# A change to a kernel

A Trainium2 kernel in raw Bass for eight cores. Each change is traced through the code before it is run; then its result is given, and at the end why.

## The inputs

From the reference program:

~~~python
D_MODEL = 1024
BATCH = 1
SEQ = 1024
DEPTH = 1
CONV_CH = D_MODEL
CONV_WIDTH = 31
HEAD_DIM = 128
HEADS_PER_GROUP = 4
ATTN_GROUPS = ((128, 1), (512, 4), (2048, 16))
N_GROUPS = len(ATTN_GROUPS)
N_ATTN_HEADS = HEADS_PER_GROUP * N_GROUPS
ATTN_WIDTH = N_ATTN_HEADS * HEAD_DIM
ATTN_OUT_WIDTH = HEADS_PER_GROUP * HEAD_DIM
BLOCK = 128
D_FF = 2816
EPS = 1e-6
IN_WIDTH = 2 * CONV_CH + 3 * ATTN_WIDTH + 2 * D_MODEL
kernel_name = "hybrid_conformer_dilated_attn_block"
_drawn_inputs = setup_inputs
def setup_inputs(seed: int = 0) -> dict:
    key = jax.random.key(seed)
    ks = jax.random.split(key, 24)
    def w(k, shape, fan_in):
        return jax.random.normal(k, shape, jnp.float32) * (fan_in ** -0.5)
    def gain(k, shape):
        return 1.0 + 0.02 * jax.random.normal(k, shape, jnp.float32)
    def small(k, shape):
        return 0.02 * jax.random.normal(k, shape, jnp.float32)
    Lr = DEPTH
    return {
        "x": jax.random.normal(ks[0], (BATCH, SEQ, D_MODEL), jnp.float32),
        "ffn1_norm": gain(ks[1], (Lr, D_MODEL)),
        "ffn1_w_gate": w(ks[2], (Lr, D_MODEL, D_FF), D_MODEL),
        "ffn1_w_up": w(ks[3], (Lr, D_MODEL, D_FF), D_MODEL),
        "ffn1_w_down": w(ks[4], (Lr, D_FF, D_MODEL), D_FF),
        "mix_norm": gain(ks[5], (Lr, D_MODEL)),
        "w_in": w(ks[6], (Lr, D_MODEL, IN_WIDTH), D_MODEL),
        "conv_dw_kernel": w(ks[7], (Lr, CONV_WIDTH, CONV_CH), CONV_WIDTH),
        "conv_dw_bias": small(ks[8], (Lr, CONV_CH)),
        "conv_ln_gain": gain(ks[9], (Lr, CONV_CH)),
        "conv_ln_bias": small(ks[10], (Lr, CONV_CH)),
        "conv_w_out": w(ks[11], (Lr, CONV_CH, D_MODEL), CONV_CH),
        "attn_w_out": w(ks[12], (Lr, ATTN_OUT_WIDTH, D_MODEL), ATTN_OUT_WIDTH),
        "w_o": w(ks[13], (Lr, D_MODEL, D_MODEL), D_MODEL),
        "ffn2_norm": gain(ks[14], (Lr, D_MODEL)),
        "ffn2_w_gate": w(ks[15], (Lr, D_MODEL, D_FF), D_MODEL),
        "ffn2_w_up": w(ks[16], (Lr, D_MODEL, D_FF), D_MODEL),
        "ffn2_w_down": w(ks[17], (Lr, D_FF, D_MODEL), D_FF),
        "final_norm": gain(ks[18], (D_MODEL,)),
    }
def setup_inputs(seed=0):
    import zlib
    import numpy as np
    out = dict(_drawn_inputs(seed))
    spreads = {}
    factors = {'ffn1_norm': 6.014,
     'mix_norm': 6.257,
     'conv_dw_bias': 34.26,
     'conv_ln_gain': 172.755,
     'conv_ln_bias': 177.68,
     'ffn2_norm': 28.902,
     'final_norm': 24.284}
    for name, (base, spread) in spreads.items():
        noise = np.random.default_rng([zlib.crc32(name.encode()), seed]).standard_normal(out[name].shape)
        drawn = base * np.exp(spread * noise) if base else spread * noise
        out[name] = __import__('jax').numpy.asarray(drawn.astype(out[name].dtype))
    for name, factor in factors.items():
        out[name] = (out[name] * factor).astype(out[name].dtype)
    return out
~~~

## The kernel

This version passes the check below. Parts that the changes do not touch are left out, as marked.

~~~python
from contextlib import ExitStack
import numpy as np
import concourse.bass as bass
from concourse import mybir
F32 = mybir.dt.float32
F32R = mybir.dt.float32r
ALU = mybir.AluOpType
ACT = mybir.ActivationFunctionType
AXX = mybir.AxisListType.X
CORES = 8
P = 128
SEQ = 1024
# ... lines 13 to 107 left out
S_CONV = _take(KT)
# ... lines 109 to 117 left out
SLAB = 1024
N_RAW = 3
N_W = RING // 2
EXTRA_FROM = ((S_V[0][3] + N_W) // 2 + N_RAW, (S_GATES + 6 + N_W) // 2 + N_RAW + 2, (S_GATES + 13 + N_W) // 2 + N_RAW + 5,
              (S_CONV + N_W) // 2 + N_RAW + 7, (S_WO + N_W) // 2 + N_RAW + 8)
# ... lines 123 to 143 left out
C_IDENT, C_MEAN = 0, P
# ... lines 145 to 175 left out
def build_block(nc, first_in, x_in, w_slabs, taps_in, consts, slopes_in, dists, final_gain, out):
    with ExitStack() as ctx:
# ... lines 178 to 186 left out
        ident = const[:, C_IDENT:C_IDENT + P]
# ... lines 188 to 238 left out
            vec = x_and_norms[:, 0:N_VEC]
            x_t = x_and_norms[:, N_VEC:].rearrange("p (k t) -> p k t", k=KT)
            first_load = x_and_norms[:, 0:N_VEC + TOKENS]
            f_hi = alloc("f_hi", [P, max(CHUNKS), TOKENS], F32R, ffn1)
            f_lo = alloc("f_lo", [P, max(CHUNKS), TOKENS], F32R, ffn1)
            squares2 = alloc("squares2", [P, 2, TOKENS], F32, ffn1)
            gbuf, hid = squares2[:, 0], squares2[:, 1]
            acc = alloc("acc", [P, TOKENS], F32, ffn1)
            half_sum = acc[:, :].rearrange("p (h t) -> p h t", h=2)
        with ExitStack() as mixer:
            alloc("norms_place", [P, N_LINE], F32, mixer)
            with ExitStack() as convolution:
                z = alloc("z", [P, KT, 2, CONV_EACH], F32, convolution)
            with ExitStack() as squares:
                y_square = alloc("y_square", [P, KT, P], F32, squares)
            alloc("z_place", [P, KT, 2, CONV_EACH], F32, mixer)
            with ExitStack() as gating:
                u_gate = alloc("u_gate", [P, 2, 2 * CONV_EACH], F32, gating)
                u_val = alloc("u_val", [P, 2, 2 * CONV_EACH], F32, gating)
            with ExitStack() as queries:
                q_tok = alloc("q_tok", [P, 2, SLOTS * P], F32, queries)
            scores_even = alloc("scores_even", [P, KEYS], F32, mixer)
            y_pairs = alloc("y_pairs", [P, 4, P], F32, mixer)
            s_buf = (scores_even, scores_odd)
            ln_rstd = alloc("ln_rstd", [P, P], F32, mixer)
            k_t = [alloc(f"k_t{g}", [P, SLOTS, BLOCKS[g] * P], F32, mixer) for g in range(GROUPS)]
            q_t = [alloc(f"q_t{g}", [P, SLOTS, P], F32, mixer) for g in range(GROUPS)]
            own_hi = alloc("own_hi", [P, KT, P], F32R, mixer)
            own_lo = alloc("own_lo", [P, KT, P], F32R, mixer)
        with ExitStack() as last:
            alloc("norms_kept", [P, N_LINE], F32, last)
            mix_a = alloc("mix_a", [P, D_MODEL], F32, last)
            x2 = mix_a
            mix = alloc("mix", [P, D_MODEL], F32, last)
            g2 = mix[:, :].rearrange("p (a b) -> p a b", a=2)
            m_hi = alloc("m_hi", [P, KT, P], F32R, last)
            sq_row = alloc("sq_row", [P, 512], F32, last)
            alloc("ln_place", [P, KT * 2 * CONV_EACH + KEYS + 5 * P - 3 * D_MODEL - 512], F32, last)
            key_raw = alloc("key_raw", [P, 3, 2 * SLAB], F32, last)
            m_lo = alloc("m_lo", [P, KT, P], F32R, last)
            h2_hi = alloc("h2_hi", [P, KT, P], F32R, last)
            h2_lo = alloc("h2_lo", [P, KT, P], F32R, last)
        ps = ctx.enter_context(nc.psum_tensor("ps", [P, 8, 512], F32))
        def pair(b):
            return ps[:, b % 8:b % 8 + 2, 0:PART]
        def part_bank(b):
            return ps[:, b % 8, 0:PART]
        def bank(n):
            return ps[:, (n + BANK_FROM) % 8, :]
        def parts(ap):
            return ap.rearrange("p (h t) -> p h t", h=2)
        def conv_columns(ap):
            return ap[:, NEAR:TOKENS].rearrange("p (s j) -> p s j", s=2)[:, :, CONV_FROM:NEAR_EACH]
        def two(ap):
# ... lines 293 to 298 stand in the diff
        LN_BANK = 4
        U_BANK = ((4, 5), (6, 7))
        VALUE_BANKS = ((4, 5, 6), (6, 2, 3), (0, 1, 2, 3))
        GATE_BANKS, YA_BANKS = (5, 6), (0, 1)
        YC_BANK, TURN_BANK, WO_BANK = (5, 6, 7, 2), (3, 4, 3, 4), (0, 1, 5, 6)
        HIDDEN_BANKS, DOWN_BANKS = ((7, 2), (0, 1)), (5, 6)
        LAST_BANKS = (7, 0, 1)
        slab_loaded = [sem(f"slab_loaded{i}") for i in range(N_SLOTS)]
        first_landed = [sem(f"first_landed{i}") for i in range(3)]
        taps_loaded, first_added = sem("taps_loaded"), sem("first_added")
        load_landed = [sem(f"load_landed{i}") for i in range(2)]
        granule_rounded, granule_split, granule_used = sem("granule_rounded"), sem("granule_split"), sem("granule_used")
        sums_made, product_ready = sem("sums_made"), sem("product_ready")
        p1_kept, u2_made, u3_made, c22_made, t5_made, c21_made, first_gate, w_made = (
            sem("p1_kept"), sem("u2_made"), sem("u3_made"), sem("c22_made"), sem("t5_made"), sem("c21_made"), sem("first_gate"),
            sem("w_made"))
        first_act, second_act = sem("first_act"), sem("second_act")
        normed, t1_made, t3_made, t2_made, t4_made = (
            sem("normed"), sem("t1_made"), sem("t3_made"), sem("t2_made"), sem("t4_made"))
        form_rounded, form_ready = sem("form_rounded"), sem("form_ready")
        slab_rounded, slab_split, slab_used = sem("slab_rounded"), sem("slab_split"), sem("slab_used")
        const_loaded, slopes_loaded = sem("const_loaded"), sem("slopes_loaded")
        dist_loaded, gain_loaded = sem("dist_loaded"), sem("gain_loaded")
        eps_made, table_loaded, zeros_made = sem("eps_made"), sem("table_loaded"), sem("zeros_made")
        x_loaded = [sem(f"x_loaded{d}") for d in range(KT)]
        prep_rounded, prep_ready = sem("prep_rounded"), sem("prep_ready")
        squared, square_added = sem("squared"), sem("square_added")
        mean_ready, rooted, rstd_ready = sem("mean_ready"), sem("rooted"), sem("rstd_ready")
        gate_ready, gate_scaled, gate_act, gate_weighted = (
            sem("gate_ready"), sem("gate_scaled"), sem("gate_act"), sem("gate_weighted"))
        up_ready, hid_made, f_rounded, f_ready = sem("up_ready"), sem("hid_made"), sem("f_rounded"), sem("f_ready")
        down_ready, down_added = sem("down_ready"), sem("down_added")
        x_turned, x_own_made = sem("x_turned"), sem("x_own_made")
        u_ready, u_scaled, u_gated, z_made = sem("u_ready"), sem("u_scaled"), sem("u_gated"), sem("z_made")
        conv_step = sem("conv_step")
        v_ready, v_made, k_ready, k_made = sem("v_ready"), sem("v_made"), sem("k_ready"), sem("k_made")
        own_made = sem("own_made")
        q_ready, q_made, q_turned, q_t_made = sem("q_ready"), sem("q_made"), sem("q_turned"), sem("q_t_made")
        y_mean_ready, y_centred, y_squared = sem("y_mean_ready"), sem("y_centred"), sem("y_squared")
        pairs_added, squares_added, y_summed = sem("pairs_added"), sem("squares_added"), sem("y_summed")
        y_var_ready, y_rooted, y_inverted, y_scaled = (
            sem("y_var_ready"), sem("y_rooted"), sem("y_inverted"), sem("y_scaled"))
        y_biased, y_act, n_rounded, n_ready = sem("y_biased"), sem("y_act"), sem("n_rounded"), sem("n_ready")
        gates_ready, gates_kept, half_made = sem("gates_ready"), sem("gates_kept"), sem("half_made")
        scores_ready, biased, max_made, max_negated = (
            sem("scores_ready"), sem("biased"), sem("max_made"), sem("max_negated"))
        exp_made, denom_inverted, p_ready = sem("exp_made"), sem("denom_inverted"), sem("p_ready")
        p_turned, p_t_made = sem("p_turned"), sem("p_t_made")
        o_ready, a_rounded, a_ready = sem("o_ready"), sem("a_rounded"), sem("a_ready")
        yc_ready, yc_gated, ya_ready, ya_gated, mixed = (
            sem("yc_ready"), sem("yc_gated"), sem("ya_ready"), sem("ya_gated"), sem("mixed"))
        m_turned, m_rounded, m_ready = sem("m_turned"), sem("m_rounded"), sem("m_ready")
        wo_ready, x2_made, x2_turned, h2_rounded, h2_ready = (
            sem("wo_ready"), sem("x2_made"), sem("x2_turned"), sem("h2_rounded"), sem("h2_ready"))
        row_squared, row_summed, row_rooted, row_inverted = (
            sem("row_squared"), sem("row_summed"), sem("row_rooted"), sem("row_inverted"))
        root_table, token_made = sem("root_table"), sem("token_made")
        gate2_ready, gate2_act, up2_ready, f2_made = (
            sem("gate2_ready"), sem("gate2_act"), sem("up2_ready"), sem("f2_made"))
        f2_turned, f2_rounded, f2_ready = sem("f2_turned"), sem("f2_rounded"), sem("f2_ready")
        down2_ready, most_added, x3_made, gained, out_stored = (
            sem("down2_ready"), sem("most_added"), sem("x3_made"), sem("gained"), sem("out_stored"))
# ... lines 361 to 487 left out
        def _(pe):
# ... lines 489 to 492 left out
            def weights(s, cols):
                return ring_slab(w_hi, s)[:, cols], ring_slab(w_lo, s)[:, cols]
            def cols(k, width=P):
                return slice(k * width, (k + 1) * width)
# ... lines 497 to 504 left out
            def both_parts(b, g, k, moving, start, stop):
                hi, lo = w_hi[:, g % RING, cols(k)], w_lo[:, g % RING, cols(k)]
                m_hi, m_lo = moving
                dst = [pair(b)[:, h] for h in range(2)]
                part = [cols(h, PART) for h in range(2)]
# ... lines 510 to 517 left out
            def statistics(n, dst):
                pe.wait_ge(const_loaded, 16)
                pe.wait_ge(square_added if n else first_added, KT)
                for h in range(2):
                    end = pe.matmul(dst(h), mean_ones, acc[:, cols(h, PART)], start=True, stop=True)
# ... lines 523 to 526 left out
            for k in range(KT):
# ... lines 528 to 530 left out
                for part, start in ((w_hi, k == 0), (w_lo, False)):
                    for w in range(2):
                        for h in range(2):
                            pe.matmul(pair(B_TILE[0] + 2 * w)[:, h], part[:, g, cols(2 * w + k % 2)],
                                      h_hi[:, k, cols(h, PART)], start=start, stop=False)
                pe.wait_ge(prep_ready, k + 1)
                for w, done in enumerate((gate_ready, up_ready)):
                    for h in range(2):
                        end = pe.matmul(pair(B_TILE[0] + 2 * w)[:, h], w_hi[:, g, cols(2 * w + k % 2)],
                                        h_lo[:, k, cols(h, PART)], start=False, stop=k == KT - 1)
# ... lines 541 to 555 left out
            def product(dst, g, n, start, stop):
# ... lines 557 to 559 left out
                for k in range(4):
                    hi, lo = w_hi[:, g % RING, cols(k)], w_lo[:, g % RING, cols(k)]
# ... lines 562 to 611 left out
            def value_slab(g, j, banks):
                s = S_V[g][j]
                pe.wait_ge(slab_split, s + 1)
                for kk in range(2):
# ... lines 616 to 618 left out
                    for b in range(BLOCKS[g]):
                        t = VALUE_COLUMNS[g][b]
                        first, end = products(bank(banks[b]), (h_hi[:, k, t], h_lo[:, k, t]),
                                              weights(s, cols(kk, 512)), k == 0, k == KT - 1)
# ... lines 623 to 630 left out
            statistics(1, lambda h: bank(4 + h)[:, 0:PART]).then_inc(mean_ready, 1)
            for d in range(KT):
                end = pe.transpose(bank(6 + d // 4)[:, cols(d % 4)], x_t[:, d, OWN:OWN + P], ident)
            end.then_inc(x_turned, 1)
            value_slab(2, 2, (0, 1, 2, 3))
            for i in range(KT):
                for w in range(2):
# ... lines 638 to 646 left out
                    for k in range(KT):
                        first, end = products(two(bank(b)[:, 0:2 * CONV_EACH]), weights(s, cols(k)),
# ... lines 649 to 662 left out
            def queries(g):
                wait_unit(Q_UNIT[g])
                for j in range(4):
                    s = S_Q[g] + j
                    pe.wait_ge(slab_split, s + 1)
                    for kk in range(2):
                        k = 2 * j + kk
                        first, end = products(bank(4 + Q_UNIT[g]), (own_hi[:, k], own_lo[:, k]),
                                              weights(s, cols(kk, 512)), k == 0, k == KT - 1)
# ... lines 672 to 674 left out
            def turn_queries(g):
                pe.wait_ge(q_made, g + 1)
                wait_unit(Q_T_UNIT[g])
                for m in range(SLOTS):
                    end = pe.transpose(bank(4 + Q_T_UNIT[g])[:, cols(m)], q_tok[:, g % 2, cols(m)], ident)
                end.then_inc(q_turned, 1)
            def key_head(g, m):
# ... lines 682 to 684 left out
                for k in range(KT):
                    first, end = products(bank(4 + n)[:, 0:hi - lo], weights(s, cols(k)),
# ... lines 687 to 701 left out
            def channel_mean(n, done):
                pe.wait_ge(y_summed, n)
                pe.matmul(bank(LN_BANK)[:, 0:P], mean_ones, ln_rstd[:, :], start=True, stop=True).then_inc(done, 1)
            def scores(m):
# ... lines 706 to 715 left out
                near, middle, far = (bank(b) for b in SCORE_BANKS[m])
                pe.matmul(near[:, 0:3 * P], q_t[0][:, m, :], k_t[0][:, m, :], start=True, stop=True).then_inc(scores_ready, 1)
                for c in range(2):
                    rows = cols(c, 2 * IN_CLASS)
# ... lines 720 to 722 left out
                for n, c in enumerate(CLASS_ORDER):
                    rows = cols(n, IN_CLASS)
                    end = pe.matmul(far[rows, 0:P], q_t[2][:, m, rows], k_t[2][:, m, c:4 * P:CLASSES], start=True, stop=True)
                end.then_inc(scores_ready, 1)
            def turn_weights(m):
# ... lines 728 to 731 left out
                for n in range(KEYS // P):
                    end = pe.transpose(bank(WEIGHT_BANKS[m][n // 4])[:, cols(n % 4)], s_buf[m % 2][:, cols(n)], ident)
                    if n % 4 == 3 or n == KEYS // P - 1:
                        end.then_inc(p_turned, 1)
            def attend(m):
                pe.wait_ge(v_made, sum(BLOCKS))
                pe.wait_ge(p_t_made, 2 * (m + 1))
                dst = bank(WEIGHT_BANKS[m][0])
                for b in range(3):
                    pe.matmul(dst[:, 0:P], v_tok[0][:, b, cols(m)], p_t[:, cols(b)], start=(b == 0), stop=False)
                for c in range(2):
                    rows = cols(c, 2 * IN_CLASS)
                    pe.matmul(dst[:, rows], v_tok[1][:, c, cols(m)], p_t[:, cols(3)][:, rows], start=False, stop=False)
                for n in range(CLASSES):
                    rows = cols(n, IN_CLASS)
                    pe.matmul(dst[:, rows], v_tok[2][:, n, cols(m)], p_t[:, cols(5)][:, rows], start=False, stop=False)
                pe.matmul(dst[:, 0:P], v_tok[1][:, 2, cols(m)], p_t[:, cols(4)], start=False, stop=True).then_inc(o_ready, 1)
            def rows_slab(s, left, banks, start, stop, done):
                pe.wait_ge(slab_split, s + 1)
                for h in range(2):
                    first, end = products(bank(banks[h]), left, weights(s, cols(h, 512)), start, stop)
# ... lines 753 to 759 left out
                        pe.wait_ge(gates_kept, 2)
                    else:
                        pe.wait_ge(v_made, sum(BLOCKS))
                for k in range(first, end):
                    rows_slab(S_GATES + w * KT + k, (own_hi[:, k], own_lo[:, k]), GATE_BANKS, k == 0, k == KT - 1, gates_ready)
            pe.wait_ge(k_made, SLOTS * GROUPS - 2)
            value_slab(1, 0, VALUE_BANKS[1])
            scores(0)
            value_slab(1, 1, VALUE_BANKS[1])
            value_slab(1, 2, VALUE_BANKS[1])
            scores(1)
            value_slab(1, 3, VALUE_BANKS[1])
            pe.wait_ge(v_made, BLOCKS[2] + 1)
            for j in range(4):
                value_slab(0, j, VALUE_BANKS[0])
            turn_weights(0)
            scores(2)
            gate_slabs(0, 0, 4)
            attend(0)
            turn_weights(1)
            gate_slabs(0, 4, 6)
            scores(3)
            channel_mean(1, y_mean_ready)
            gate_slabs(0, 6, 8)
            attend(1)
            turn_weights(2)
            gate_slabs(1, 0, 2)
            channel_mean(2, y_var_ready)
            attend(2)
            gate_slabs(1, 2, 3)
            turn_weights(3)
            gate_slabs(1, 3, 5)
            attend(3)
            gate_slabs(1, 5, 8)
            pe.wait_ge(p_t_made, 6)
            for k in range(SLOTS):
                pe.wait_ge(a_ready, k + 1)
                rows_slab(S_ATTN + k, (a_hi[:, k], a_lo[:, k]), YA_BANKS, k == 0, k == SLOTS - 1, ya_ready)
            def turn_mixed(j):
                pe.wait_ge(mixed, j + 1)
                if j >= 2:
                    pe.wait_ge(m_ready, j - 1)
                for i in range(2):
                    end = pe.transpose(quarter(TURN_BANK[j])[:, cols(i)], mix[:, cols(2 * j + i)], ident)
                end.then_inc(m_turned, 1)
            pe.wait_ge(n_ready, 1)
            pe.wait_ge(gates_kept, 4)
            for j in range(4):
                for half in range(2):
                    s = S_CONV + 2 * j + half
                    pe.wait_ge(slab_split, s + 1)
                    for i in range(4):
                        k = 4 * half + i
                        first, end = products(quarter(YC_BANK[j]), (n_hi[:, k], n_lo[:, k]), weights(s, cols(i, 256)),
# ... lines 814 to 828 stand in the diff
                s = S_WO + n
                if j == 2:
                    pe.wait_ge(yc_gated, 2)
                pe.wait_ge(slab_split, s + 1)
                for i in range(4):
                    k = 4 * half + i
                    if n == 2 and i == 0:
                        turn_mixed(3)
                    if j == 0 and k % 2 == 0:
                        pe.wait_ge(m_ready, k // 2 + 1)
                    first, end = products(quarter(WO_BANK[j]), (m_hi[:, k], m_lo[:, k]), weights(s, cols(i, 256)),
                                          k == 0, k == KT - 1)
                    if i == 0:
                        opened(s, first)
                if half:
                    end.then_inc(wo_ready, 1)
                if n in RESIDUAL_AFTER:
                    turn_residual(RESIDUAL_AFTER.index(n))
            def hidden_chunk(n):
                width, banks = FF2[n], HIDDEN_BANKS[n % 2]
                if n >= 2:
                    pe.wait_ge(f2_made, n - 1)
                per = SLAB // (2 * width)
                for k in range(KT):
                    s = S_UP2[n] + k // per
                    if k % per == 0:
                        pe.wait_ge(slab_split, s + 1)
                    if n == 0:
                        if k == 2:
                            turn_residual(3)
                        pe.wait_ge(h2_ready, k + 1)
                    elif k == (4 if n == 1 else 0):
                        turn_hidden(n - 1)
                    for w, done in enumerate((gate2_ready, up2_ready)):
                        at = k % per * 2 + w
                        first, end = products(bank(banks[w])[:, 0:width], (h2_hi[:, k], h2_lo[:, k]),
                                              weights(s, cols(at, width)), k == 0, k == KT - 1)
                        if at == 0:
                            opened(s, first)
                        if k == KT - 1:
                            end.then_inc(done, 1)
            def turn_hidden(n):
                pe.wait_ge(f2_made, n + 1)
                if n == 0:
                    pe.wait_ge(h2_ready, KT)
                if n >= 2:
                    pe.wait_ge(f2_ready, n - 1)
                for i in range(FF2[n] // P):
                    end = pe.transpose(bank(TURN_BANK[n % 2])[:, cols(i)], f2[:, n % 2, cols(i)], ident)
                end.then_inc(f2_turned, 1)
            def down_chunk(n):
                pe.wait_ge(f2_ready, n + 1)
                for i in range(FF2[n] // P):
                    f = 4 * n + i
# ... lines 883 to 886 left out
            def last_down_chunk(n):
                pe.wait_ge(f2_ready, n + 1)
                for b, (lo, hi) in zip(LAST_BANKS, LAST_PIECES):
                    for f in range(LAST_FEATURES, FT):
# ... lines 891 to 893 left out
                        _, end = products(bank(b)[:, 0:hi - lo], (f2_hi[:, f], f2_lo[:, f]), weights(s, slice(lo, hi)),
# ... lines 895 to 906 left out
        def _(act):
# ... lines 908 to 910 left out
            a.activation(row_rstd[:, 0:1], eps[:, :], ACT.Copy).then_inc(table_loaded, 1)
# ... lines 912 to 918 left out
            def split_to(g):
                while ops_done[0] < len(F_OPS) and F_OPS[ops_done[0]][2] < g:
# ... lines 921 to 931 left out
                    a.activation(ringed(w_hi, first, n, wide), staged(d, at, n, wide), ACT.Copy).then_inc(granule_rounded, n)
                    ops_done[0] += 1
            def split_until(n):
                split_to(G_END)
                for s in range(done[0], min(n, N_SLABS)):
# ... lines 937 to 942 left out
                    a.activation(ring_slab(w_hi, s), raw_slab(s), ACT.Copy).then_inc(slab_rounded, 1)
                    done[0] = s + 1
            def at_slab(s):
                split_until(s + N_W)
# ... lines 947 to 951 left out
            for d in range(KT):
# ... lines 953 to 955 left out
                a.activation(h_hi[:, d], x_t[:, d], ACT.Copy,
# ... lines 957 to 969 left out
            def round_form(n):
                a.activation(form_hi(n), form_temp(n), ACT.Copy).then_inc(form_rounded, 1)
            def round_hidden1(i):
                act.wait_ge(hid_made, i + 1)
                a.activation(f_hi[:, i - FIRST_TILE[chunk_of(i)]], hid, ACT.Copy).then_inc(f_rounded, 1)
# ... lines 975 to 1001 left out
            for c, n in enumerate(CHUNKS):
                for i in range(max(PLAIN, FIRST_TILE[c]), FIRST_TILE[c] + n):
# ... lines 1004 to 1011 left out
                    a.activation(gbuf[:, first_part], part_bank(B_TILE[i] + 1), ACT.Copy).then_inc(p1_kept, 1)
# ... lines 1013 to 1028 left out
            for h in range(2):
                a.activation(rstd[:, h * PART:(h + 1) * PART], bank(4 + h)[:, 0:PART], ACT.Sqrt,
                             bias=eps[:, :]).then_inc(rooted, 1)
            act.wait_ge(x_turned, 1)
            for h in range(2):
                a.activation(x_own[:, h * 512:(h + 1) * 512], bank(6 + h), ACT.Copy).then_inc(x_own_made, 1)
            def keep_values(g, n0):
                for b in range(BLOCKS[g]):
                    t = FIRST_BLOCK[g] + b
                    act.wait_ge(v_ready, n0 + b + 1)
                    a.activation(v_tok[g][:, b, :], bank(VALUE_BANKS[g][b]), ACT.Copy,
# ... lines 1040 to 1048 left out
            def keep_queries(g):
# ... lines 1050 to 1055 left out
                a.activation(q_tok[:, g % 2], bank(4 + Q_UNIT[g]), ACT.Copy,
                             scale=tok_rstd[:, OWN_BLOCK:OWN_BLOCK + 1]).then_inc(q_made, 1)
            def keep_turned_queries(g):
                act.wait_ge(q_turned, g + 1)
                turned = bank(4 + Q_T_UNIT[g]).rearrange("p (m t b c) -> p m t b c", m=SLOTS, b=2, c=2)
                sorted_q = q_t[g][:, :, :].rearrange("p m (c b t) -> p m t b c", b=2, c=2)
                for c in range(2):
                    a.activation(sorted_q[:, :, :, :, c], turned[:, :, :, :, c], ACT.Copy).then_inc(q_t_made, 1)
# ... lines 1064 to 1077 left out
            def normalise(m):
                act.wait_ge(denom_inverted, m + 1)
                a.activation(s_buf[m % 2][:, :], s_buf[m % 2][:, :], ACT.Copy,
                             scale=denom[:, m:m + 1]).then_inc(p_ready, 1)
            def keep_turned_weights(m):
                for n in range(2):
                    width = min(512, KEYS - 512 * n)
                    act.wait_ge(p_turned, 2 * m + n + 1)
                    a.activation(p_t[:, 512 * n:512 * n + width], bank(WEIGHT_BANKS[m][n])[:, 0:width],
                                 ACT.Copy).then_inc(p_t_made, 1)
            def round_output(m):
                act.wait_ge(o_ready, m + 1)
                a.activation(in_order(a_hi[:, m, :]), in_classes(bank(WEIGHT_BANKS[m][0])[:, 0:P]), ACT.Copy).then_inc(a_rounded, 1)
            at_slab(S_V[1][0])
            exponentials(0)
            at_slab(S_V[1][1])
            normalise(0)
            at_slab(S_V[1][3])
            keep_values(1, 4)
            exponentials(1)
            at_slab(S_V[0][0])
            normalise(1)
            at_slab(S_V[0][3])
            keep_values(0, 7)
            keep_turned_weights(0)
            at_slab(S_GATES + 3)
            round_output(0)
            exponentials(2)
            keep_turned_weights(1)
            at_slab(S_GATES + 5)
            normalise(2)
            at_slab(S_GATES + 7)
            def keep_gates(w):
                for h in range(2):
                    act.wait_ge(gates_ready, 2 * w + h + 1)
                    a.activation(gates[:, w, h * 512:(h + 1) * 512], bank(GATE_BANKS[h]), ACT.Tanh,
                                 scale=half_rstd[:, :]).then_inc(gates_kept, 1)
            act.wait_ge(half_made, 1)
            keep_gates(0)
            exponentials(3)
            round_output(1)
            keep_turned_weights(2)
            normalise(3)
            at_slab(S_GATES + 9)
            act.wait_ge(y_var_ready, 1)
            a.activation(ln_rstd[:, :], bank(LN_BANK)[:, 0:P], ACT.Sqrt, bias=eps[:, :]).then_inc(y_rooted, 1)
            round_output(2)
            at_slab(S_GATES + 10)
            keep_turned_weights(3)
            at_slab(S_GATES + 11)
            act.wait_ge(y_biased, KT)
            a.activation(y[:, :, :], y[:, :, :], ACT.Silu).then_inc(y_act, 1)
            at_slab(S_GATES + 12)
            round_output(3)
            at_slab(S_GATES + 13)
            act.wait_ge(y_act, 1)
            a.activation(n_hi[:, :, :], y[:, :, :], ACT.Copy).then_inc(n_rounded, 1)
            at_slab(S_GATES + 15)
# ... lines 1136 to 1142 stand in the diff
            def row_squares(n, i, lo, hi):
                if n or i:
                    act.wait_ge(row_squared, 2 * n + i)
                a.activation(sq_row[:, 0:hi - lo], x2[:, lo:hi], ACT.Square, accum_out=row_sq[:, n, i:i + 1]).then_inc(
                    row_squared, 1)
            def row_root(n):
                act.wait_ge(row_summed, n + 1)
                a.activation(row_rstd[:, n:n + 1], row_sq[:, n, 0:1], ACT.Sqrt, scale=1.0 / D_MODEL,
                             bias=eps[:, :]).then_inc(row_rooted, 1)
            for j in range(4):
                at_slab(S_WO + RESIDUAL_AFTER[j] if j < 3 else S_UP2[0] + 2)
                if j % 2:
                    act.wait_ge(x2_made, j + 1)
# ... lines 1156 to 1162 stand in the diff
            act.wait_ge(row_inverted, 1)
            def gate_hidden(n):
                act.wait_ge(gate2_ready, n + 1)
                if n >= 2:
                    act.wait_ge(f2_made, n - 1)
                a.activation(g2[:, n % 2, 0:FF2[n]], bank(HIDDEN_BANKS[n % 2][0])[:, 0:FF2[n]], ACT.Silu,
                             scale=row_rstd[:, 0:1]).then_inc(gate2_act, 1)
            def round_hidden(n):
                tiles = FF2[n] // P
                act.wait_ge(f2_turned, n + 1)
                a.activation(f2_hi[:, 4 * n:4 * n + tiles, :],
                             bank(TURN_BANK[n % 2])[:, 0:FF2[n]].rearrange("p (i t) -> p i t", i=tiles),
                             ACT.Copy).then_inc(f2_rounded, 1)
            gate_hidden(0)
            for n in range(1, len(FF2)):
                at_slab(S_UP2[n] + (4 if n == 1 else 0))
                round_hidden(n - 1)
                at_slab(S_UP2[n] + 8 * FF2[n] // 512 - (2 if n + 1 == len(FF2) else 1))
                gate_hidden(n)
                if n + 1 < len(FF2):
                    at_slab(S_DOWN2[n - 1] + FF2[n - 1] // P - 1)
            at_slab(N_SLABS)
            round_hidden(len(FF2) - 1)
            act.wait_ge(row_inverted, 1)
            a.activation(row_rstd[:, 1:2], eps[:, :], ACT.Sqrt).then_inc(root_table, 1)
            act.wait_ge(root_table, 1)
            for i, (lo, hi) in enumerate(LAST_PIECES):
                act.wait_ge(x3_made, i + 1)
                row_squares(1, i, lo, hi)
            row_root(1)
            act.wait_ge(gained, 1)
            act.wait_ge(row_inverted, 2)
            a.activation(mix[:, 0:FROM_ACT], mix[:, 0:FROM_ACT], ACT.Copy, scale=row_rstd[:, 1:2]).then_inc(final_made[0], 1)
            act.wait_ge(final_made[0], 1)
            act.dma_start(out[:, 0:FROM_ACT], mix[:, 0:FROM_ACT]).then_inc(out_stored, 16)
        @block.vector
        def _(dve):
            v = nc.vector
            v.memset(eps[:, :], EPS).then_inc(eps_made, 1)
            v.memset(gbuf[:, first_part], 0.0).then_inc(zeros_made, 1)
            done, ops_done = [0], [0]
            def split_to(g):
                while ops_done[0] < len(F_OPS) and F_OPS[ops_done[0]][2] < g:
                    d, at, first, n, wide = F_OPS[ops_done[0]]
                    dve.wait_ge(granule_rounded, first + n)
                    v.tensor_tensor(ringed(w_lo, first, n, wide), staged(d, at, n, wide),
                                    ringed(w_hi, first, n, wide).bitcast(F32), ALU.subtract).then_inc(granule_split, n)
                    ops_done[0] += 1
            def split_until(n):
                split_to(G_END)
                for s in range(done[0], min(n, N_SLABS)):
                    dve.wait_ge(slab_rounded, s + 1)
                    v.tensor_tensor(ring_slab(w_lo, s), raw_slab(s), ring_slab(w_hi, s).bitcast(F32),
                                    ALU.subtract).then_inc(slab_split, 1)
                    done[0] = s + 1
            def at_slab(s):
                split_until(s + N_W)
# ... lines 1220 to 1406 left out
            def token_factor(b):
                if b:
                    dve.wait_ge(token_made, b)
                v.scalar_tensor_tensor(ln_rstd[:, :], rstd[:, TOKEN_BLOCKS[b]], 1.0, ident, ALU.mult, ALU.mult,
# ... lines 1411 to 1444 left out
            for i in range(KT):
                at_slab(S_U + 2 * i)
                for w, dst in enumerate((u_gate, u_val)):
# ... lines 1448 to 1452 left out
                    v.tensor_tensor(two(dst[:, i % 2]), two(bank(U_BANK[i % 2][w])[:, 0:2 * CONV_EACH]),
# ... lines 1454 to 1462 left out
            def keep_keys(g, m):
                (lo, hi), n = SPAN[g], (2 - g) * SLOTS + m
                dve.wait_ge(k_ready, n + 1)
                v.tensor_tensor(k_t[g][:, m, :], bank(4 + K_UNIT + n)[:, 0:hi - lo], rstd[:, lo:hi],
# ... lines 1467 to 1479 left out
            def soften(m):
                for g in range(GROUPS):
# ... lines 1482 to 1484 left out
                    v.scalar_tensor_tensor(s_buf[m % 2][:, at], dist[:, at], slopes[:, n:n + 1],
                                           bank(SCORE_BANKS[m][g])[:, 0:SCORED[g]], ALU.mult,
# ... lines 1487 to 1494 left out
            def rest_of_output(m):
                dve.wait_ge(a_rounded, m + 1)
                v.tensor_tensor(in_order(a_lo[:, m, :]), in_classes(bank(WEIGHT_BANKS[m][0])[:, 0:P]),
# ... lines 1498 to 1508 left out
            conv_steps(10)
            at_slab(S_V[0][0])
            invert_sum(1)
            conv_steps(10)
            at_slab(S_V[0][1])
            conv_steps(10)
            at_slab(S_V[0][3])
            conv_steps(12)
            at_slab(S_GATES + 1)
            soften(2)
            at_slab(S_GATES + 3)
            rest_of_output(0)
            invert_sum(2)
            conv_steps(CONV_STEPS)
            at_slab(S_GATES + 5)
            soften(3)
            at_slab(S_GATES + 7)
            dve.wait_ge(y_mean_ready, 1)
            v.tensor_tensor(y[:, :, :], y[:, :, :], over_tiles(bank(LN_BANK)[:, 0:P]), ALU.subtract).then_inc(y_centred, 1)
            dve.wait_ge(y_centred, 1)
            v.tensor_tensor(y_square[:, :, :], y[:, :, :], y[:, :, :], ALU.mult).then_inc(y_squared, 1)
            dve.wait_ge(y_squared, 1)
            v.tensor_tensor(y_square[:, 0:4], y_square[:, 0:4], y_square[:, 4:8], ALU.add).then_inc(squares_added, 1)
            dve.wait_ge(squares_added, 1)
            v.tensor_tensor(y_square[:, 0:2], y_square[:, 0:2], y_square[:, 2:4], ALU.add).then_inc(squares_added, 1)
            dve.wait_ge(squares_added, 2)
            v.tensor_tensor(ln_rstd[:, :], y_square[:, 0], y_square[:, 1], ALU.add).then_inc(y_summed, 1)
            rest_of_output(1)
            invert_sum(3)
            at_slab(S_GATES + 9)
            dve.wait_ge(y_rooted, 1)
            v.reciprocal(ln_rstd[:, :], ln_rstd[:, :]).then_inc(y_inverted, 1)
            dve.wait_ge(y_inverted, 1)
            v.tensor_tensor(y[:, :, :], y[:, :, :], over_tiles(ln_rstd[:, :]), ALU.mult).then_inc(y_scaled, 1)
            dve.wait_ge(y_scaled, 1)
            for i in range(KT):
                v.tensor_scalar(y[:, i, :], y[:, i, :], vec[:, V_LNG + i:V_LNG + i + 1], vec[:, V_LNB + i:V_LNB + i + 1],
                                ALU.mult, ALU.add).then_inc(y_biased, 1)
            rest_of_output(2)
            at_slab(S_GATES + 12)
            rest_of_output(3)
            at_slab(S_GATES + 13)
            dve.wait_ge(n_rounded, 1)
            v.tensor_tensor(n_lo[:, :, :], y[:, :, :], n_hi[:, :, :].bitcast(F32), ALU.subtract).then_inc(n_ready, 1)
            at_slab(S_ATTN + 3)
            for h in range(2):
                at = slice(h * 512, (h + 1) * 512)
                dve.wait_ge(ya_ready, h + 1)
                dve.wait_ge(gates_kept, 2 + h + 1)
                v.scalar_tensor_tensor(mix_a[:, at], gates[:, 1, at], 1.0, bank(YA_BANKS[h]), ALU.add,
                                       ALU.mult).then_inc(ya_gated, 1)
            def rest_of_mixed(j):
                dve.wait_ge(m_rounded, j + 1)
                v.tensor_tensor(m_lo[:, 2 * j:2 * j + 2, :], quarter(TURN_BANK[j]).rearrange("p (i t) -> p i t", i=2),
# ... lines 1563 to 1568 stand in the diff
                v.scalar_tensor_tensor(mix[:, at], gates[:, 0, at], 1.0, quarter(YC_BANK[j]), ALU.add,
                                       ALU.mult).then_inc(yc_gated, 1)
# ... lines 1571 to 1584 stand in the diff
                at = slice(j * 256, (j + 1) * 256)
                dve.wait_ge(wo_ready, j + 1)
                v.scalar_tensor_tensor(x2[:, at], quarter(WO_BANK[j]), 0.5, x_own[:, at], ALU.mult,
                                       ALU.add).then_inc(x2_made, 1)
            at_slab(S_WO + WO_LAST[0] - 1)
            residual(0)
            at_slab(S_WO + WO_LAST[1] - 1)
            residual(1)
            at_slab(S_WO + WO_LAST[2] - 1)
            residual(2)
            at_slab(S_WO + RESIDUAL_AFTER[0])
            rest_of_h2(0)
            at_slab(S_WO + WO_LAST[3] - 1)
            rest_of_h2(1)
            residual(3)
            at_slab(S_WO + RESIDUAL_AFTER[2])
            rest_of_h2(2)
            at_slab(S_UP2[0] + 2)
            rest_of_h2(3)
            dve.wait_ge(row_squared, 2)
            v.tensor_tensor(row_sq[:, 0, 0:1], row_sq[:, 0, 0:1], row_sq[:, 0, 1:2], ALU.add).then_inc(row_summed, 1)
            dve.wait_ge(row_rooted, 1)
            v.reciprocal(row_rstd[:, 0:1], row_rstd[:, 0:1]).then_inc(row_inverted, 1)
            at_slab(S_UP2[0] + 7)
            dve.wait_ge(row_inverted, 1)
            def weigh_hidden(n):
                dve.wait_ge(up2_ready, n + 1)
                dve.wait_ge(gate2_act, n + 1)
                if n >= 2:
                    dve.wait_ge(f2_turned, n - 1)
                v.scalar_tensor_tensor(f2[:, n % 2, 0:FF2[n]], bank(HIDDEN_BANKS[n % 2][1])[:, 0:FF2[n]], row_rstd[:, 0:1],
                                       g2[:, n % 2, 0:FF2[n]], ALU.mult, ALU.mult).then_inc(f2_made, 1)
            def rest_of_hidden(n):
                tiles = FF2[n] // P
                dve.wait_ge(f2_rounded, n + 1)
                v.tensor_tensor(f2_lo[:, 4 * n:4 * n + tiles, :],
                                bank(TURN_BANK[n % 2])[:, 0:FF2[n]].rearrange("p (i t) -> p i t", i=tiles),
                                f2_hi[:, 4 * n:4 * n + tiles, :].bitcast(F32), ALU.subtract).then_inc(f2_ready, 1)
            weigh_hidden(0)
            for n in range(1, len(FF2)):
                at_slab(S_UP2[n] + (4 if n == 1 else 0))
                rest_of_hidden(n - 1)
                at_slab(S_UP2[n] + 8 * FF2[n] // 512 - (2 if n + 1 == len(FF2) else 1))
                weigh_hidden(n)
                if n + 1 < len(FF2):
                    at_slab(S_DOWN2[n - 1] + FF2[n - 1] // P - 1)
            split_until(N_SLABS - 1)
            rest_of_hidden(len(FF2) - 1)
            split_until(N_SLABS)
            for h in range(2):
                at = slice(h * 512, (h + 1) * 512)
                dve.wait_ge(down2_ready, h + 1)
                v.scalar_tensor_tensor(x2[:, at], bank(DOWN_BANKS[h]), 0.5, x2[:, at], ALU.mult,
                                       ALU.add).then_inc(most_added, 1)
            def close_piece(i):
# ... lines 1640 to 1642 left out
                v.scalar_tensor_tensor(x2[:, lo:hi], bank(LAST_BANKS[i])[:, 0:hi - lo], 0.5, x2[:, lo:hi], ALU.mult,
                                       ALU.add).then_inc(x3_made, 1)
            def gain_piece(i):
                lo, hi = LAST_PIECES[i]
                dve.wait_ge(x3_made, i + 1)
                v.tensor_tensor(mix[:, lo:hi], x2[:, lo:hi], gain_row[:, lo:hi], ALU.mult).then_inc(gained, 1)
# ... lines 1649 to 1675 left out
    end = WINDOW * (core // 2 + 1) + core % 2
# ... lines 1677 to 1694 left out
def _loads(t):
    gate, up, down = (t[n][0] for n in ("ffn1_w_gate", "ffn1_w_up", "ffn1_w_down"))
    for c, n in enumerate(CHUNKS):
        first = FIRST_TILE[c]
        for i in range(first, first + n):
            g, u = _columns(gate, i * P), _columns(up, i * P)
            half = SLAB // 2
# ... lines 1702 to 1704 left out
            yield np.concatenate([g, u] if i < PLAIN else [g[:, :half], u[:, half:], g[:, half:], u[:, :half]], axis=1)
# ... lines 1706 to 1711 left out
def _slabs(t):
# ... lines 1713 to 1743 left out
    for j in range(4):
        for half in range(2):
            yield rows[half, :, :, j].transpose(1, 0, 2).reshape(P, SLAB)
    rows = t["w_o"][0].reshape(2, 4, P, 4, 256)
    for j, half in WO_ORDER:
        yield rows[half, :, :, j].transpose(1, 0, 2).reshape(P, SLAB)
# ... lines 1750 to 1783 left out
    for core in range(CORES):
# ... lines 1785 to 1797 left out
    for core in range(CORES):
# ... lines 1799 to 1801 left out
~~~

## The check

Each version is built for the chip and then run in the instruction-level simulator with its race detector on. The run must end, and the outputs must be finite and agree with the reference within bounds. A version can fail by a data race, a semaphore race, a deadlock, NaN or inf, wrong values, a read of memory that it has not written, or a refusal by the build. The simulator fills memory that was never written with NaN and refuses most reads of bytes that still belong to an earlier tile. The race detector takes semaphore waits and drains, with what follows from them, as order. Queue order serves between TensorE's matmuls and transposes, except in the row-tile case below; on another engine it does not order a compute instruction's write after an earlier compute instruction's read, whatever the distance. It also counts as data races, when nothing orders them, two engines on one PSUM bank and 32-partition quadrant, reads included; two matmuls from different row tiles of one tiling mode into one bank and quadrant; and two Pool instructions in which different Q7 cores both read or both write the same 16 partitions, the cores being counted from each operand's start partition. A wait on an engine's compute instruction covers its earlier compute instructions. Most reads of SBUF or PSUM bytes last written under another tensor's name are refused, padding included.

## Change 1, to the kernel above

~~~diff
--- before.py
+++ after.py
@@ -293,6 +293,8 @@
             return ap.rearrange("p (s j) -> p s j", s=2)
         def quarter(b):
             return bank(b)[:, 0:2 * P]
+        def residual_quarter(j):
+            return bank(TURN_BANK[j])[:, j // 2 * 2 * P:(j // 2 + 1) * 2 * P]
         SET_A, SET_B = (7, 0, 1), (2, 3, 4)
         SCORE_BANKS = (SET_A, SET_A, SET_B, SET_A)
         WEIGHT_BANKS = (SET_A, SET_B, SET_A, SET_B)
@@ -814,15 +816,14 @@
                                               k == 0, k == KT - 1)
                         if i == 0:
                             opened(s, first)
+                    if j >= 2 and half == 0:
+                        turn_mixed(j - 2)
                 end.then_inc(yc_ready, 1)
-                if j:
-                    turn_mixed(j - 1)
+            turn_mixed(2)
             def turn_residual(j):
                 pe.wait_ge(x2_made, j + 1)
-                if j >= 2:
-                    pe.wait_ge(h2_ready, 2 * (j - 1))
                 for i in range(2):
-                    end = pe.transpose(quarter(TURN_BANK[j])[:, cols(i)], x2[:, cols(2 * j + i)], ident)
+                    end = pe.transpose(residual_quarter(j)[:, cols(i)], x2[:, cols(2 * j + i)], ident)
                 end.then_inc(x2_turned, 1)
             pe.wait_ge(ya_gated, 2)
             for n, (j, half) in enumerate(WO_ORDER):
@@ -1136,7 +1137,7 @@
             keep_gates(1)
             at_slab(S_ATTN + 3)
             for j in range(4):
-                at_slab(S_CONV + 2 * j + 3)
+                at_slab(S_CONV + 2 * j + 4)
                 act.wait_ge(m_turned, j + 1)
                 a.activation(m_hi[:, 2 * j:2 * j + 2, :], quarter(TURN_BANK[j]).rearrange("p (i t) -> p i t", i=2),
                              ACT.Copy).then_inc(m_rounded, 1)
@@ -1156,7 +1157,7 @@
                     row_squares(0, j // 2, j // 2 * 512, (j // 2 + 1) * 512)
                 act.wait_ge(x2_turned, j + 1)
                 for k in (2 * j, 2 * j + 1):
-                    a.activation(h2_hi[:, k, :], quarter(TURN_BANK[j])[:, k % 2 * P:k % 2 * P + P], ACT.Copy,
+                    a.activation(h2_hi[:, k, :], residual_quarter(j)[:, k % 2 * P:k % 2 * P + P], ACT.Copy,
                                  scale=vec[:, V_NORM2 + k:V_NORM2 + k + 1]).then_inc(h2_rounded, 1)
             row_root(0)
             at_slab(S_UP2[0] + 7)
@@ -1563,6 +1564,8 @@
                                 m_hi[:, 2 * j:2 * j + 2, :].bitcast(F32), ALU.subtract).then_inc(m_ready, 1)
             for j in range(4):
                 at_slab(S_CONV + 2 * j)
+                if j >= 2:
+                    rest_of_mixed(j - 2)
                 at = slice(j * 256, (j + 1) * 256)
                 dve.wait_ge(yc_ready, j + 1)
                 dve.wait_ge(gates_kept, 2)
@@ -1571,14 +1574,13 @@
                 dve.wait_ge(ya_gated, j // 2 + 1)
                 dve.wait_ge(yc_gated, j + 1)
                 v.tensor_tensor(mix[:, at], mix[:, at], mix_a[:, at], ALU.add).then_inc(mixed, 1)
-                if j:
-                    rest_of_mixed(j - 1)
+            rest_of_mixed(2)
             split_until(S_WO + N_W - 1)
             rest_of_mixed(3)
             def rest_of_h2(j):
                 dve.wait_ge(h2_rounded, 2 * j + 2)
                 for k in (2 * j, 2 * j + 1):
-                    v.scalar_tensor_tensor(h2_lo[:, k, :], quarter(TURN_BANK[j])[:, k % 2 * P:k % 2 * P + P],
+                    v.scalar_tensor_tensor(h2_lo[:, k, :], residual_quarter(j)[:, k % 2 * P:k % 2 * P + P],
                                            vec[:, V_NORM2 + k:V_NORM2 + k + 1], h2_hi[:, k, :].bitcast(F32),
                                            ALU.mult, ALU.subtract).then_inc(h2_ready, 1)
             def residual(j):
~~~

### Trace

1. The diff, hunk by hunk.
- New `residual_quarter(j)`: banks 3, 4, 3, 4. Columns are 0:256 for j=0,1 and 256:512 for j=2,3.
- PE conv loop: `turn_mixed(j-2)` sits after half 0 for j=2,3, and `turn_mixed(2)` after the loop. Semaphores are mixed, m_ready and m_turned.
- PE `turn_residual`: the wait `h2_ready >= 2*(j-1)` for j>=2 goes, and the destination becomes `residual_quarter`.
- ACT: m_hi rounding follows `at_slab(S_CONV+2j+4)` instead of +3.
- ACT: h2_hi reads `residual_quarter`.
- DVE: `rest_of_mixed(j-2)` comes before the j=2,3 gating, and `rest_of_mixed(2)` after the loop.
- DVE: h2_lo reads `residual_quarter`.

2. Operands. Each slice is 256 fp32 columns, so 256:512 ends exactly at the 2 KiB bank. The index `k % 2 * P` runs within 0:256 of the slice, and k=2j,2j+1 match transposes i=0,1. The transposes are fp32 into PSUM, and ACT and DVE may read PSUM. Writer and readers use the same helper, so values and bounds are fine.

3. Does the delayed turning deadlock in the conv loop? PE at S_CONV+4 runs `turn_mixed(0)`, which needs mixed 1. DVE makes that at j=0 from yc_ready 1, which is already issued. ACT j=0 does `at_slab(S_CONV+4)`, then waits for m_turned 1. DVE j=2 does the same at_slab, then waits for m_rounded 1. PE has no further need before `turn_mixed(0)` except slab_split S_CONV+5, which DVE made at its j=0 or j=1 `at_slab`. At S_CONV+6, `turn_mixed(1)` needs mixed 2, made before DVE j=2. DVE j=3 waits for m_rounded 2, and ACT j=1 gives it. Then yc_ready 4 follows from PE's slab S_CONV+7. No cycle appears here.

4. What about the tail? The generator yields 8 conv slabs, so S_WO = S_CONV+8. ACT j=2 does `at_slab(S_WO)`, whose last rounding reuses the slot of slab S_WO-1. The guard and `opened` are left out. Even if release comes only when PE opens S_WO, PE gets there: `turn_mixed(2)` needs mixed 3 and m_ready 1, and k=0 needs m_ready 1. ACT then rounds m 2, and DVE's `rest_of_mixed(2)` gives m_ready 3. ACT j=3 does `at_slab(S_WO+2)`. PE runs `turn_mixed(3)` at n=2, i=0, needing mixed 4 and m_ready 2. If n=2 is slab (0,1), it then needs m_ready 3 for k=4 and opens S_WO+2; only k=6 needs m_ready 4. ACT is released and rounds m 3, and DVE follows. The exact WO_ORDER is left out, but no printed line closes a cycle.

5. Are the mixed turns safe in banks 3 and 4? `turn_mixed(2)` rewrites bank 3 after m_ready 1, `turn_mixed(3)` bank 4 after m_ready 2. Each m_ready comes from DVE after m_rounded, so the ACT read is covered too. PE consumes all m_ready values for j=0 of w_o (k=6 needs 4), so `turn_residual(0)` and (1) follow every mixed read provided they come after that slab. They also need x2_made, which needs the finished w_o output. That closes.

6. Now the removed wait. `turn_residual(2)` writes bank 3 columns 256:512, and `turn_residual(0)` wrote bank 3 columns 0:256. ACT reads the first half for h2_hi tiles 0,1, and DVE reads it in `rest_of_h2(0)`. Columns are disjoint, but the bank and all four quadrants are shared. The Trainium skill's PSUM page says that two engines on one bank × quadrant collide even at disjoint columns. So an order is needed: what holds PE's third turn behind DVE's `rest_of_h2(0)`?

7. First candidate: `pe.wait_ge(x2_made, 3)`. DVE's order is residual(0), residual(1), residual(2), `at_slab(S_WO + RESIDUAL_AFTER[0])`, rest_of_h2(0). The third x2_made increment precedes the bank 3 reads, so this wait gives no order for them.

8. Second candidate: slab_split. PE turns residual 2 after slab n = RESIDUAL_AFTER[2] <= 7, having waited for at most slab_split S_WO+8. Which increments does DVE make only after rest_of_h2(0)? It has already run `at_slab(S_WO+WO_LAST[2]-1)`, which splits through S_WO+WO_LAST[2]-1+N_W. Three finished quarters take six slabs, so WO_LAST[2] >= 5 and that count is at least S_WO+4+N_W.

9. How small can N_W be? Its value is left out, but the code bounds it. DVE does `split_until(S_WO+N_W-1)` and then rest_of_mixed(3), which needs m_turned 4. PE issues that at n=2 after `slab_split >= S_WO+3`. With N_W = 3 only S_WO+2 splits would exist, and the earlier passing version would hang. So N_W >= 4, and DVE has reached at least S_WO+8 splits before rest_of_h2(0). PE's slab wait is therefore met without that read having happened.

10. Third candidate: the other PE waits in this stretch. `yc_gated 2`, `ya_gated 2`, mixed 4 and m_ready up to 4 all come before residual(0). wo_ready is PE's own signal. `turn_residual(1)` waits only for x2_made 2. None implies h2_ready 2, and `h2_ready` is not consulted until `hidden_chunk(0)`, after the WO loop. The order is absent.

11. Does j=3 share this? `turn_residual(3)` writes bank 4 after x2_made 4. DVE runs rest_of_h2(1) before residual(3), and rest_of_h2(1) waits for h2_rounded 4, covering ACT's bank 4 reads. That one closes by the covering rule for an engine's earlier instructions. The j=2 case lacks this because residual(2) stands before rest_of_h2(0).

12. Later use: `turn_hidden(0)` on bank 3 keeps `h2_ready >= KT`, so that is safe. The h2 values are computed from the right columns.

13. Weighing. Reordered conv turning and slices hold. The fault met first is PE's transposes for residual 2 into bank 3 with no order against the reads of bank 3 in `rest_of_h2(0)`. Disjoint columns do not help, since the check counts bank and quadrant. The forecast is a data race, a PSUM bank conflict.

Verdict before the run: it fails with a data race (chance of passing: 7 in 100).

### Result

The version failed with a data race.

~~~text
PsumBankConflict: PSUM bank conflict (core 0): PE WRITE(ps) and the earlier DVE READ(ps) both use PSUM bank 7, partitions 0-31, and nothing orders them: the earlier instruction is DVE instruction #908 and engine PE is only synchronized with DVE instructions through #905.
Prior Instruction I-9441 : DVE TensorScalarPtr out=[dt.float32r@h2_lo_set+128:[[1024, 128], [1, 128]]] in=[dt.float32@ps_set+3712:[[4096, 128], [1, 128]], dt.float32@x_and_norms_set+17:[[5680, 128], [1, 1]], dt.float32@h2_hi_set+128:[[1024, 128], [1, 128]]] op0=AluOpType.mult reverse0=False op1=AluOpType.subtract reverse1=False apply_transpose=False is_tensor_scalar_addr=False is_scalar_tensor_tensor=True is_tensor_tensor_scan=False negate_second_output=False  update:S[h2_ready]++1
Current Instruction I-5694 :  PE Matmult wait:S[x2_made]>=3 out=[dt.float32@ps_set+3840:[[4096, 128], [1, 128]]] in=[dt.float32@const_set:[[256, 128], [1, 128]], dt.float32@mix_a_set+512:[[1024, 128], [1, 128]]] start_tensor_calc=True stop_tensor_calc=True is_transpose=True tile_size=(128, 128) tile_position=(0, 0) 
~~~

## Trying a fix

Steps 6 to 10 found it. DVE #908 (`h2_lo` at 128, `ps` at 3712) is k=1 of `rest_of_h2(0)`; PE's `x2_made` >= 3, covering DVE through #905, precedes the transpose to 3840 in bank 7. The removed wait must return, for j=2 only: step 11 clears j=3.

~~~diff
--- before.py
+++ after.py
@@ -823,4 +823,6 @@
             def turn_residual(j):
                 pe.wait_ge(x2_made, j + 1)
+                if j == 2:
+                    pe.wait_ge(h2_ready, 2)
                 for i in range(2):
                     end = pe.transpose(residual_quarter(j)[:, cols(i)], x2[:, cols(2 * j + i)], ident)
~~~

`h2_ready` >= 2 puts the third turn behind both DVE reads of `rest_of_h2(0)`, which themselves follow ACT's reads through `h2_rounded` 2. The passing version held this wait at the same place, with the same order in DVE and ACT, so a deadlock is unlikely. The fourth turn follows `rest_of_h2(1)` through `x2_made` 4. The remaining risk is a fault in the reordered conv turns or near left-out slab guards, hidden so far. Chance of passing: 90 in 100.

The patched version passed the check.

The patched version passed, and it was not run on a chip. The patch cures the fault: the third turn now follows the bank's readers. It gives up the overlap of that turn with `rest_of_h2(0)`, and keeps the half-bank columns, the reordered conv turns and the dropped wait at j=3. "The removed wait must return" is too strong: by the printed code, sending that turn and its two readers to `WO_BANK[0]` would also do, since `x2_made` >= 3 covers the read in `residual(0)` and the bank's next writer, `hidden_chunk(1)`, comes after PE's wait for `h2_ready` >= KT.

## Why change 1 failed

The rule comes from the check: two engines on one PSUM bank and 32-partition quadrant need an order, even at disjoint columns. Before the change, `pe.wait_ge(h2_ready, 2 * (j - 1))`, which is 2 at j=2, put the reads of `rest_of_h2(0)` before the third turn.

The Trainium skill's PSUM page measures such an overlap on trn2 as `PSUM_COLLISION`, with mostly wrong reader data. A chip would be harmed when the accesses overlap. This version on a chip: not run.

The trace in hindsight. The forecast of the trace was right. Steps 6, 7 and 10 decided it, and they hold: the shared bank, the third `x2_made` raised before `rest_of_h2(0)`, and no other wait that stands in. Steps 8 and 9 exclude slab_split soundly: at least S_WO+4+N_W with N_W at least 4 gives S_WO+8.

Steps 3 and 4 rested partly on left-out lines (the slot guard, `opened`, the order in `WO_ORDER`). The patched version keeps the conv reordering that they examined, and its pass settles those doubts for the simulator. Step 11 named j=3 safe, and the patched version passed with no `h2_ready` wait there.

To carry over. When a change drops a PE wait because the new PSUM columns are disjoint, check whether the other engines' reads and writes of the same bank and quadrant are still ordered, and look at whether the remaining wait's increment comes before or after those accesses in the other engine's program.
